# A change to a kernel

A Trainium2 kernel in raw Bass. Each change is traced through the code before it is run; then its result is given, and at the end why.

## The inputs

From the reference program:

~~~python
D_MODEL = 1024
BATCH = 1
SEQ = 512
DEPTH = 1
GLA_HEADS = 4
GLA_DK = D_MODEL // 2
GLA_DV = D_MODEL
GLA_GATE_RANK = 16
GLA_TAU = 16.0
GLA_CHUNK = 64
DSA_HEADS = 8
DSA_HEAD_DIM = 128
DSA_LATENT = 256
IDX_HEADS = 8
IDX_DIM = 64
DSA_TOPK = 256
Q_BLOCK = 128
PEER_HEADS = 8
PEER_NKEYS = 128
PEER_NEXPERTS = PEER_NKEYS * PEER_NKEYS
PEER_DKEY = 256
PEER_TOPK = 16
PEER_TOKEN_BLOCK = 128
NORM_EPS = 1e-6
IN_SIZES = (GLA_DK, GLA_DK, GLA_DV, GLA_DV, GLA_GATE_RANK,
            DSA_HEADS * DSA_HEAD_DIM, DSA_LATENT, IDX_HEADS * IDX_DIM, IDX_DIM, IDX_HEADS,
            D_MODEL, D_MODEL)
IN_TOTAL = sum(IN_SIZES)
DEPTH_2 = 2
N_MIXERS = 2
EXPAND = 2
D_INNER = EXPAND * D_MODEL
POOL_WINDOWS = (2, 4, 8, 16)
N_POOL_GROUPS = len(POOL_WINDOWS)
POOL_GROUP_DIM = D_INNER // N_POOL_GROUPS
SB_HEADS = 16
SB_QK_DIM = 64
SB_V_DIM = D_INNER // SB_HEADS
SB_QK_WIDTH = SB_HEADS * SB_QK_DIM
RMS_EPS = 1e-6
N_POOL_LAYERS = (DEPTH_2 + 1) // 2
N_SB_LAYERS = DEPTH_2 // 2
def setup_inputs(seed=0):
    out = dict(first_inputs(seed))
    for name, value in second_inputs(seed + 1).items():
        if name != "x":
            out[name + "_2"] = value
    return out
def setup_inputs(seed=0):
    import zlib
    import numpy as np
    out = dict(_drawn_inputs(seed))
    spreads = {}
    factors = {'gla_b_gate': 7.435,
     'gla_norm_g': 4.142,
     'dsa_kv_norm_g': 3.523,
     'norm_g_2': 3.241,
     'pool_scale_2': 5.688,
     'norm_f_2': 2.718}
    for name, (base, spread) in spreads.items():
        noise = np.random.default_rng([zlib.crc32(name.encode()), seed]).standard_normal(out[name].shape)
        drawn = base * np.exp(spread * noise) if base else spread * noise
        out[name] = __import__('jax').numpy.asarray(drawn.astype(out[name].dtype))
    for name, factor in factors.items():
        out[name] = (out[name] * factor).astype(out[name].dtype)
    return out
~~~

## The kernel

This version passes the check below. Parts that the changes do not touch are left out, as marked.

~~~python
import concourse.bass as bass
from concourse import mybir
P = 128
F32 = mybir.dt.float32
F32R = mybir.dt.float32r
BF16 = mybir.dt.bfloat16
U32 = mybir.dt.uint32
I32 = mybir.dt.int32
ACT = mybir.ActivationFunctionType
ALU = mybir.AluOpType
AX = mybir.AxisListType
S = 512
TT = S // P
D = 1024
KT = D // P
EPS = 1e-6
GH, GDK, GDV, CH = 4, 128, 256, 64
TAU = 16.0
DH, LAT, IH, IDD, TOPK = 8, 256, 8, 64, 128
PH, NK, PK = 8, 128, 16
ET = 8
NCHUNK = NK // ET
UH = 6
VEC_PARTS = (("b_ada", 48), ("norm1_g", 8), ("norm2_g", 8), ("final_norm_g", 8), ("gla_b_gate", 4),
             ("gla_norm_g", 8), ("dsa_kv_norm_g", 2), ("norm_g0", 8), ("norm_g1", 8), ("norm_f", 8),
             ("pool_scale", 16))
TG = 32
WINDOWS = (2, 4, 8, 16)
SBH = 16
NEG = -1e30
TAKEN = -3e38
NADA = 6 * KT
W_L1, W_G, W_ZA, W_A, W_ZB, W_B, W_O = 0, 24, 40, 48, 56, 64, 72
W_Q = 80
W_U = W_Q + PH * (2 + UH)
W_TAB = W_U + 8
W_V = W_Q + 2 * PH + NK
W_POOL = W_V + NK
W_SB = W_POOL + 64
W_END = W_SB + 64
RAW, SPLIT = 4, 2
NCONST = 20
NSMALL = 16 * 3
NSEL = 75
SEL_SHIFTED = 63
SB_REGIONS = [[(0, 0, 128), (512, 128, 384)], [(128, 128, 128), (1024, 256, 256)],
              [(256, 256, 128), (896, 384, 128)], [(384, 384, 128)]]
class Steps:
    def __init__(self, sem, *names):
        self.sem, self.names = sem, names
    def at(self, turn, name):
        return len(self.names) * turn + self.names.index(name) + 1
def lin_halves(first, count):
    return [("lin", w, part) for w in range(first, first + count) for part in range(2)]
def schedule_gla():
    main = []
    for h in range(GH):
        fill = lin_halves(W_G + 4 * h, 4)
        main += [("prep", h), *fill[0:3], ("attn", h), fill[3], ("kv", h, 0), ("kv", h, 1), fill[4], ("kv", h, 2),
                 fill[5], ("kv", h, 3), fill[6], ("o", h), fill[7], ("ms", h)]
    side = [("mask", 0)]
    for tt in range(1, TT):
        side += [("idx", tt, h) for h in range(IH)] + [("fill", tt)]
        side += [("top", tt, r) for r in range(TOPK // 8)] + [("mask", tt)]
    share = [2 if item[0] == "idx" else 1 for item in side]
    out, done = [("ckv",)], 0
    for n, item in enumerate(main):
        out.append(item)
        while done < len(side) and sum(share[:done + 1]) * len(main) <= sum(share) * (n + 1):
            out.append(side[done])
            done += 1
    return out
def schedule_dsa():
    fill = lin_halves(W_ZA, 2 * KT)
    out = [("ga", n) for n in range(KT)] + fill[:2] + [("qlat", 0)]
    done = 2
    for i in range(DH * TT + 1):
        if i < DH * TT:
            out.append(("score", i))
        if i % TT == TT - 1 and i // TT + 1 < DH:
            out.append(("qlat", i // TT + 1))
        if done < len(fill):
            out.append(fill[done])
            done += 1
        if i >= 1:
            out.append(("pt", i - 1))
            if i % TT == 0:
                out += [("out", i // TT - 1), ("oval", i // TT - 1)]
    return out
def build(nc, io):
    base = 16512
    def sb(name, shape, dt, kb):
        return nc.alloc_sbuf_tensor_at(name, shape, dt, offset=base + int(kb * 1024))
    xT = sb("xT", [P, KT, S], F32, 0)
    ah = sb("ah", [P, KT, S], F32R, 16)
    al = sb("al", [P, KT, S], F32R, 32)
    raw = [sb(f"raw{i}", [P, D], F32, 48 + 4 * i) for i in range(RAW)]
    wh = [sb(f"wh{i}", [P, D], F32R, 64 + 4 * i) for i in range(SPLIT)]
    wl = [sb(f"wl{i}", [P, D], F32R, 72 + 4 * i) for i in range(SPLIT)]
    cpos = [80.0]
    def const(name, shape, dt=F32):
        n = 1
        for d in shape[1:]:
            n *= d
        size = n * (2 if dt == BF16 else 4)
        t = sb(name, shape, dt, cpos[0])
        cpos[0] += (size + 31) // 32 * 32 / 1024
        return t
    ident = const("ident", [P, P])
    ones = const("ones", [P, P])
# ... lines 111 to 164 left out
    bh = sb("bh", [P, KT, S], F32R, 137)
    bl = sb("bl", [P, KT, S], F32R, 153)
    qlat = sb("qlat", [P, 2, S], F32, 169)
# ... lines 168 to 203 left out
    ch = sb("ch", [P, KT, S], F32R, 89)
    cl = sb("cl", [P, KT, S], F32R, 105)
    dh = sb("dh", [P, KT, S], F32R, 121)
    dl = sb("dl", [P, KT, S], F32R, 137)
# ... lines 208 to 213 left out
    SW = 1280
# ... lines 215 to 224 left out
    psum = nc.alloc_psum_tensor("psum", [P, 8, S], F32)
# ... lines 226 to 229 left out
    gate_table = nc.dram_tensor("gate_table", (S // TG, P, NK * TG), F32, kind="Internal").ap()
    act_table = nc.dram_tensor("act_table", (NK, P, S), F32, kind="Internal").ap()
    sem = nc.alloc_semaphore
# ... lines 233 to 239 left out
    tile_done = sem("tile_done")
    evacuated = sem("evacuated")
# ... lines 242 to 251 left out
    GP = Steps(sem("gla_pe"), "gate", "attn", "ket", "kv0", "kv1", "kv2", "kv3", "o", "ms")
    GA = Steps(sem("gla_act"), "abs", "exp", "ln", "eb", "enb", "ekd", "ket", "sq0", "sq1", "lnms", "rstd")
    GD = Steps(sem("gla_dve"), "min", "logalpha", "cumsum", "dif", "qd", "ki", "ke", "attn",
               *[f"s{c}" for c in range(1, 8)], "og0", "og1", "y0", "y1")
    CP = Steps(sem("ckv_pe"), "ms", "iw", "ckvn")
    CA = Steps(sem("ckv_act"), "sq0", "sq1", "ln", "rstd", "n0", "n1")
    CD = Steps(sem("ckv_dve"), "c0", "c1", "iw")
    idx_mm, idx_relu, idx_acc = sem("idx_mm"), sem("idx_relu"), sem("idx_acc")
    top_step = sem("top_step")
    ga_hi, ga_lo = sem("ga_hi"), sem("ga_lo")
    uk_here = [sem("uk_here0"), sem("uk_here1")]
    DP_q, DP_s, DP_t, DP_o, DP_v = sem("qlat_mm"), sem("logit_mm"), sem("probT_mm"), sem("olat_mm"), sem("oval_mm")
    DA_q, DA_e, DA_n, DA_o, DA_v = sem("qlat_out"), sem("prob_exp"), sem("prob_norm"), sem("olat_out"), sem("oval_out")
    DD = Steps(sem("dsa_dve"), "bias", "logit", "max", "inv")
    pT_out = sem("probT_out")
    y_step, y_hi, y_lo = sem("y_step"), sem("y_hi"), sem("y_lo")
    db_hi, db_lo = sem("dsaout_hi"), sem("dsaout_lo")
    pq_out, ps_mm = sem("pq_out"), sem("ps_mm")
    sel = sem("sel_step")
    sel_exp = sem("sel_exp")
    sT_mm, sT_step = sem("slotT_mm"), sem("slotT_step")
    HOT = Steps(sem("hot_step"), "key1", "key2", "gates")
    table_mm, table_out = sem("table_mm"), sem("table_out")
    table_stored = [sem("table_stored0"), sem("table_stored1")]
    act_stored = [sem(f"act_stored{j}") for j in range(4)]
    chunk_here = [sem("chunk_here0"), sem("chunk_here1")]
    e_mul, e_hi, e_lo = sem("e_mul"), sem("e_hi"), sem("e_lo")
    pl_step, pl_hi, pl_lo = sem("pool_step"), sem("pool_hi"), sem("pool_lo")
    pw_y, pw_hi, pw_lo = sem("pooly"), sem("pooly_hi"), sem("pooly_lo")
    SB = {name: sem("sb_" + name) for name in ("qk", "cum", "o",
                                               "abs", "exp", "ln", "hi", "a", "yhi", "zabs", "zexp", "zln", "zsig",
                                               "lb", "lo", "mask", "losplit", "sum", "amask", "zlog", "silu", "y", "ylo")}
    def groups(eng, count, body):
        if count == 1:
            body(0)
        else:
            with eng.Fori(0, count) as g:
                body(g)
    def item_of(table, index):
        return table[bass.ds(index, 1), :, :].rearrange("a p n -> p (a n)")
    PL_END, n = [], 0
    for half in range(2):
        for t in range(8):
            n += 2 * half + t // 4 + 1 + 3
            PL_END.append(n)
    SEQ_G, SEQ_D = schedule_gla(), schedule_dsa()
    block_cm = nc.Block()
    block = block_cm.__enter__()
    lin_segments = [("w_in", 0, W_L1, W_A), ("w_branch_a", 0, W_A, W_ZB), ("w_in", W_A, W_ZB, W_B),
                    ("w_branch_b", 0, W_B, W_O), ("w_out", 0, W_O, W_Q)]
    @block.sync
    def _(sp):
        def load(table, first, count, w, width=D):
            def four(g):
                for j in range(RAW):
                    sp.wait_ge(weights_split, w + 4 * g + j - RAW + 1)
                    sp.dma_start(raw[j][:, 0:width], item_of(table, first + 4 * g + j)).then_inc(raw_here[j], 16)
            groups(sp, count // RAW, four)
        sp.dma_start(cb[:, :], io["c"].broadcast_to([P, D])).then_inc(c_here, 16)
        for i in range(4):
            sp.dma_start(ada_first[:, i, :, :], io["w_ada"][4 * i:4 * i + 4].rearrange("t p n -> p t n"))\
                .then_inc(ada_first_here[i], 16)
        for j in range(RAW):
            sp.dma_start(raw[j][:, :], item_of(io["w_in"], j)).then_inc(raw_here[j], 16)
        load(io["w_in"], RAW, W_A - RAW, RAW)
        for name, first, w, end in lin_segments[1:]:
            load(io[name], first, end - w, w)
        with sp.Fori(0, PH) as h:
            for t in range(2 + UH):
                table, at = (io["peer_w_q"], 2 * h + t) if t < 2 else (io["peer_u"], UH * h + t - 2)
                sp.wait_ge(weights_split, W_Q + (2 + UH) * h + t - RAW + 1)
                sp.dma_start(raw[t % RAW][:, :], item_of(table, at)).then_inc(raw_here[t % RAW], 16)
        load(io["peer_u"], PH * UH, NK - PH * UH, W_U)
        load(io["peer_v"], 0, NK, W_V)
        for half in range(2):
            w = W_POOL + 32 * half
            load(io["pool_w_in"], 16 * half, 16, w)
            load(io["pool_w"], 8 * half, 8, w + 16, width=D // 2)
            load(io["pool_w_out"], 8 * half, 8, w + 24)
        for half in range(2):
            w = W_SB + 32 * half
            load(io["sb_w_in"], 24 * half, 24, w)
            load(io["sb_w_out"], 8 * half, 8, w + 24)
    @block.gpsimd
    def _(pool):
        steps = [
            pool.memset(ident[:, :], 0.0), pool.memset(ones[:, :], 1.0), pool.memset(strict[:, :], 1.0),
            pool.memset(block_causal[:, :], 1.0), pool.memset(neg[:, :], NEG),
            pool.memset(chunk_start[:, :], 1.0), pool.memset(zero[:, :], 0.0), pool.memset(eps[:, :], EPS),
            pool.memset(one[:, :], 1.0),
            pool.iota(iota_row[:, :], pattern=[[1, P]], base=0, channel_multiplier=0,
                      allow_small_or_imprecise_dtypes=True),
            pool.iota(iota16[:, :], pattern=[[1, PK]], base=0, channel_multiplier=0,
                      allow_small_or_imprecise_dtypes=True),
            pool.iota(relpos[:, :], pattern=[[1, 896]], base=-384, channel_multiplier=-1,
                      allow_small_or_imprecise_dtypes=True),
        ]
        for ins in steps:
            ins.then_inc(const_pool, 1)
        n = len(steps)
        pool.wait_ge(const_pool, n)
        for ins in (
            pool.affine_select(out=ident[:, :], in_=ident[:, :], compare_op=ALU.not_equal, fill=1.0, base=0,
                               pattern=[[-1, P]], channel_multiplier=1),
            pool.affine_select(out=strict[:, :], in_=strict[:, :], compare_op=ALU.is_gt, fill=0.0, base=0,
                               pattern=[[1, P]], channel_multiplier=-1),
            pool.affine_select(out=block_causal[:, :], in_=block_causal[:, :], compare_op=ALU.is_ge, fill=0.0,
                               base=0, pattern=[[1, P]], channel_multiplier=-1),
            pool.memset(chunk_start[:, :].rearrange("p (c t) -> p c t", t=CH)[:, :, 0:1], 0.0),
        ):
            ins.then_inc(const_pool, 1)
        pool.wait_ge(const_pool, n + 4)
        pool.memset(block_causal[0:CH, CH:P], 0.0).then_inc(const_pool, 1)
        pool.tensor_tensor(trilr[:, :], ones[:, :], strict[:, :], ALU.subtract).then_inc(const_pool, 1)
        pool.wait_ge(const_pool, n + 6)
        pool.tensor_tensor(trilr[:, :], trilr[:, :].bitcast(F32), ident[:, :], ALU.subtract).then_inc(const_pool, 1)
        pool.tensor_tensor(onesr[:, :], ones[:, :], zero[:, 0:1].broadcast_to([P, P]), ALU.add)\
            .then_inc(const_pool, 1)
        assert n + 8 == NCONST
        def split(w, j, g, width, first=False):
            s = j % SPLIT
            pool.wait_ge(raw_here[j], 16 * (g + 1))
            if not first:
                pool.wait_ge(tile_done, w - SPLIT + 1)
            pool.tensor_tensor(wh[s][:, 0:width], raw[j][:, 0:width], zero[:, 0:1].broadcast_to([P, width]),
                               ALU.add).then_inc(split_step, 1)
            pool.wait_ge(split_step, w + 1)
            pool.tensor_tensor(wl[s][:, 0:width], raw[j][:, 0:width], wh[s][:, 0:width].bitcast(F32),
                               ALU.subtract).then_inc(weights_split, 1)
        for j in range(RAW):
            split(j, j, 0, D, first=j < SPLIT)
        for w, count, width in [(RAW, W_POOL + 16 - RAW, D), (W_POOL + 16, 8, D // 2), (W_POOL + 24, 24, D),
                                (W_POOL + 48, 8, D // 2), (W_POOL + 56, W_END - W_POOL - 56, D)]:
            with pool.Fori(0, count // RAW) as g:
                for j in range(RAW):
                    split(w + 4 * g + j, j, w // 4 + g, width)
    @block.tensor
    def _(pe):
        def products(out, whi, wlo, ahi, alo, start, stop):
            pe.matmul(out, whi, ahi, start=start, stop=False, skip_group_check=True)
            pe.matmul(out, whi, alo, start=False, stop=False, skip_group_check=True)
            return pe.matmul(out, wlo, ahi, start=False, stop=stop, skip_group_check=True)
        def lin(w, j, hi, lo, k0=0, kt=KT, free=True, part=None, ready=None):
            if part != 1:
                pe.wait_ge(weights_split, w + 1)
                if free:
                    pe.wait_ge(evacuated, w - 3)
            s = j % SPLIT
            ks = range(kt) if part is None else range(kt // 2 * part, kt // 2 * (part + 1))
            for k in ks:
                if ready is not None:
                    pe.wait_ge(ready[0], ready[1] + k + 1)
                cols = slice(P * k, P * k + P)
                mm = products(acc[j], wh[s][:, cols], wl[s][:, cols], hi[:, k0 + k, :], lo[:, k0 + k, :],
                              k == 0, k == kt - 1)
            if part != 0:
                mm.then_inc(tile_done, 1)
        def lin_start(w, hi, lo, sem, base, free=True):
            for j in range(4):
                lin(w + j, j, hi, lo, free=free, ready=(sem, base) if j == 0 else None)
        def lin_loop(w, count, hi, lo):
            def four(g):
                for j in range(4):
                    lin(w + 4 * g + j, j, hi, lo)
            groups(pe, count // 4, four)
        def lin_tokens(w, turns, hi, lo):
            def turn(g):
                for j in range(4):
                    pe.wait_ge(weights_split, w + 4 * g + j + 1)
                    if j == 0:
                        pe.wait_ge(evacuated, w + 4 * g)
# ... lines 423 to 437 left out
        def norm(o):
            for k in range(KT):
                pe.wait_ge(nsq_done, KT * o + k + 1)
                pe.matmul(aux[0], ones[:, :], nsq[:, k % 2, :], start=k == 0, stop=k == KT - 1)\
                    .then_inc(nmm_done, 1)
        pe.wait_ge(const_pool, NCONST)
        norm(0)
        lin_start(0, ah, al, nlo_done, 0, free=False)
# ... lines 446 to 449 left out
        for item in SEQ_G:
# ... lines 451 to 490 left out
            elif kind == "kv":
                h, t = item[1:]
                if t == 0:
                    pe.wait_ge(GA.sem, GA.at(h, "ket"))
                    pe.wait_ge(GD.sem, GD.at(h, "attn"))
                    if h:
                        pe.wait_ge(GA.sem, GA.at(h - 1, "rstd"))
# ... lines 498 to 525 left out
            elif kind == "idx":
# ... lines 527 to 530 left out
                else:
                    pe.wait_ge(evacuated, W_G)
                    pe.wait_ge(CD.sem, CD.at(0, "iw"))
                rows = slice(IDD * (h % 2), IDD * (h % 2) + IDD)
                pe.matmul(aux[3][:, 0:P * (tt + 1)], iq[rows, h // 2, P * tt:P * tt + P],
                          ik[rows, 0:P * (tt + 1)], start=True, stop=True).then_inc(idx_mm, 1)
        for item in SEQ_D:
# ... lines 538 to 546 left out
            elif kind == "qlat":
# ... lines 548 to 551 left out
                elif h == 0:
                    pe.wait_ge(GA.sem, GA.at(GH - 1, "rstd"))
                    pe.wait_ge(idx_relu, 3 * IH)
                    pe.wait_ge(evacuated, W_ZA)
                for c in range(2):
                    mm = pe.matmul(aux[2 + c], uk[:, h % 2, P * c:P * c + P], qk[:, h, :], start=True, stop=True)
# ... lines 558 to 580 left out
            elif kind == "out":
                h = item[1]
                pe.wait_ge(pT_out, TT * (h + 1))
                if h + 1 < DH:
                    pe.wait_ge(DA_q, h + 2)
                for c in range(2):
                    for b in range(TT):
                        mm = pe.matmul(aux[2 + c][:, P * b:S], ckvn[:, b, P * c:P * c + P], pT[:, b, P * b:S],
                                       start=b == 0, stop=b == TT - 1, skip_group_check=True)
                mm.then_inc(DP_o, 1)
            elif kind == "oval":
                h = item[1]
                pe.wait_ge(DA_o, h + 1)
                for c in range(2):
                    mm = pe.matmul(aux[2], uv[:, h % 2, c, :], olat[:, c, :], start=c == 0, stop=c == 1)
                mm.then_inc(DP_v, 1)
        lin_loop(W_ZB, 8, ah, al)
        pe.wait_ge(db_lo, KT)
        lin_loop(W_B, 8, bh, bl)
        lin_start(W_O, ah, al, y_lo, 0)
        lin_loop(W_O + 4, 4, ah, al)
        norm(1)
        for h in range(PH):
            w = W_Q + (2 + UH) * h
            for t in range(3):
                lin(w + t, t, ah, al, ready=(nlo_done, KT) if h == t == 0 else None)
            for side in range(2):
                pe.wait_ge(evacuated, w + side + 1)
                if h >= 2:
                    pe.wait_ge(sel, NSEL * (h - 2) + 24)
                for t in range(TT):
                    mm = pe.matmul(aux[2 * (h % 2) + side][:, P * t:P * t + P], pq[:, h % 2, side, P * t:P * t + P],
                                   keys[:, side, :], start=True, stop=True)
                mm.then_inc(ps_mm, 1)
            for t in range(3, 2 + UH):
                lin(w + t, t % 4, ah, al)
        lin_loop(W_U, 4, ah, al)
        pe.wait_ge(sel, NSEL * PH)
        for part in range(3):
            for t in range(TT):
                mm = pe.transpose(aux[part][:, P * t:P * t + P], slots[:, part, t, :], ident[:, :])
            mm.then_inc(sT_mm, 1)
        lin_loop(W_U + 4, 4, ah, al)
        pe.wait_ge(sT_step, 8)
        def table(g, first):
            for b in range(8):
                lin(W_TAB + 8 * g + b, b % 4, ah, al)
# ... lines 628 to 640 left out
        lin_loop(W_V - 8, 8, ah, al)
        def experts(g, first=False, last=False):
            for e in range(2 * ET):
                v = W_V + 2 * ET * g + e
# ... lines 645 to 649 left out
                for d in range(KT):
                    cols = slice(P * d, P * d + P)
                    mm = products(psum[:, (d + 4) % 8, :], wh[e % 2][:, cols], wl[e % 2][:, cols], eh[:, e % 4, :],
                                  el[:, e % 4, :], first and e == 0, last and e == 2 * ET - 1)
                mm.then_inc(tile_done, 1)
        experts(0, first=True)
        with pe.Fori(1, NCHUNK // 2 - 1) as g:
            experts(g)
        experts(NCHUNK // 2 - 1, last=True)
        norm(2)
        norm(3)
        for half in range(2):
            w = W_POOL + 32 * half
            lin_start(w, ah, al, nlo_done, 2 * KT)
            lin_loop(w + 4, 12, ah, al)
            for n in range(8):
                if n % 4 == 0:
                    pe.wait_ge(pl_lo, 8 * half + n + 4)
                lin(w + 16 + n, n % 4, ch, cl, k0=n // 4 * 4, kt=4)
            pe.wait_ge(pw_lo, 8 * half + 8)
            lin_loop(w + 24, 8, dh, dl)
        norm(4)
        def scores(i):
            hd = i % 8
            rows = slice(64 * (hd % 2), 64 * (hd % 2) + 64)
            q, k = sqk[rows, hd // 2, :], sqk[rows, 4 + hd // 2, :]
            if i:
                pe.wait_ge(SB["lo"], i)
            for b in range(TT):
                for at, c0, n in SB_REGIONS[b]:
                    mm = pe.matmul(aux3[:, at:at + n], k[:, P * b:P * b + P], q[:, c0:c0 + n],
                                   start=True, stop=True, skip_group_check=True)
            mm.then_inc(SB["qk"], 1)
        for half in range(2):
            w = W_SB + 32 * half
            lin_start(w, ah, al, nlo_done, 3 * KT)
            lin_loop(w + 4, 4, ah, al)
            pe.wait_ge(evacuated, w + 8)
            scores(8 * half)
            lin_tokens(w + 8, 2, ah, al)
            pe.wait_ge(evacuated, w + 16)
            for hd in range(8):
# ... lines 692 to 695 left out
                if i:
                    pe.wait_ge(SB["sum"], i)
                plan = [(trilr, b, b) for b in range(TT)] + [(onesr, b, c) for b in range(TT) for c in range(b + 1, TT)]
                sums = []
# ... lines 700 to 707 left out
                for n, (mat, src, to, m) in enumerate(sums):
                    mm = pe.matmul(acc3[:, to:to + m], mat[:, :], src, start=banks[n] not in banks[:n],
                                   stop=banks[n] not in banks[n + 1:], skip_group_check=True)
                mm.then_inc(SB["cum"], 1)
                pe.wait_ge(weights_split, w + 16 + hd + 1)
                pe.wait_ge(evacuated, w + 16 + hd)
                s = hd % SPLIT
                for kk in range(KT):
                    cols = slice(P * kk, P * kk + P)
                    mm = products(acc[0], wh[s][:, cols], wl[s][:, cols], ah[:, kk, :], al[:, kk, :],
                                  kk == 0, kk == KT - 1)
                mm.then_inc(tile_done, 1)
                pe.wait_ge(SB["amask"], i + 1)
                if i:
                    pe.wait_ge(SB["y"], i)
                for b in range(TT):
                    for at, c0, n in SB_REGIONS[b]:
                        mm = pe.matmul(aux[3][:, c0:c0 + n], sv[:, b, P * hd:P * hd + P], sa[:, at:at + n],
                                       start=at == 0, stop=b == TT - 1, skip_group_check=True)
                mm.then_inc(SB["o"], 1)
            pe.wait_ge(SB["ylo"], 8 * half + 8)
            lin_loop(w + 24, 8, ch, cl)
        norm(5)
    @block.scalar
    def _(act):
        def evac(w, j, dst, func=ACT.Copy, done=None, scale=1.0):
            act.wait_ge(tile_done, w + 1 if done is None else done)
            act.activation(dst, acc[j], func, scale=scale).then_inc(evacuated, 1)
        def evac_loop(w, count, dst, func=ACT.Copy, scale=1.0):
            def four(g):
                for j in range(4):
                    evac(w + 4 * g + j, j, dst[:, bass.ds(4 * g + j, 1), :].rearrange("p a n -> p (a n)"), func,
                         scale=scale)
            if count == 4:
                for j in range(4):
                    evac(w + j, j, dst[:, j, :], func, scale=scale)
            else:
                groups(act, count // 4, four)
        def evac_tokens(w, turns, dst):
            for g in range(turns):
                for j in range(4):
                    evac(w, j, dst[:, j, S * g:S * g + S], done=w + 4 * g + 4)
        def log_exp():
            act.preload_act_table_set("natural_log_exp_and_others")
        def inverse_root(log, out, total, count, log_done, turn, done):
            act.activation(log, total, ACT.Ln, scale=1.0 / count, bias=eps[:, :]).then_inc(log_done, 1)
            act.wait_ge(log_done, turn)
            act.activation(out, log, ACT.Exp, scale=-0.5).then_inc(done, 1)
        def norm(o, ready, base, split=None, shift=None, per=1):
            for k in range(KT):
                act.wait_ge(ready, base if ready is xin_here else base + per * (k + 1))
                if k >= 2 or o:
                    act.wait_ge(nmm_done, KT * o + k - 1)
                act.activation(nsq[:, k % 2, :], xT[:, k, :], ACT.Square).then_inc(nsq_done, 1)
            act.wait_ge(nmm_done, KT * o + KT)
            inverse_root(nlog[:, :], nrs[:, :], aux[0], D, nln_done, o + 1, ninv_done)
            if shift is not None:
                act.wait_ge(ada_done, split + 1)
            if split is not None:
                for k in range(KT):
                    act.wait_ge(nxn_done, KT * split + k + 1)
                    act.activation(ah[:, k, :], nxn[:, k % 2, :], ACT.Identity,
                                   bias=zero[:, 0:1] if shift is None else shift[:, k:k + 1]).then_inc(nhi_done, 1)
        act.dma_start(xT[:, :, :], io["x"]).then_inc(xin_here, 16)
        for dst, name in ((vec, "vec"), (gwu, "gla_w_gate_up"), (keys, "peer_sub_keys")):
# ... lines 773 to 782 left out
        for w, dst in enumerate(outs):
            evac(w, w % 4, dst, done=w // 4 * 4 + 4 if 12 <= w < 20 else None)
            if w < 16:
                act.wait_ge(ada_used, 16 + 2 * max(w - 2, 0))
# ... lines 787 to 789 left out
        for item in SEQ_G:
            kind = item[0]
            if kind == "ckv":
                act.wait_ge(evacuated, 4)
                for k in range(2):
                    act.activation(gt1[:, k, :], ckv[:, k, :], ACT.Square).then_inc(CA.sem, 1)
                act.wait_ge(CP.sem, CP.at(0, "ms"))
                inverse_root(nlog[:, :], nrs[:, :], aux[0], LAT, CA.sem, CA.at(0, "ln"), CA.sem)
                act.wait_ge(CP.sem, CP.at(0, "ckvn"))
                for b in range(2):
                    act.activation(ckvn[:, 2 * b:2 * b + 2, :].rearrange("p a n -> p (a n)"), psum[:, 5 + b, :],
                                   ACT.Copy).then_inc(CA.sem, 1)
            elif kind == "lin":
                w, part = item[1:]
                h, r = divmod(w - W_G, 4)
                if part == 0 or r == 0:
                    continue
                if r == 1:
                    for n in range(2):
                        evac(w - 1 + n, (w - 1 + n) % 4, gr[:, 2 * h + n, :], ACT.Silu)
                    log_exp()
                else:
                    act.wait_ge(GD.sem, GD.at(h, "ke"))
                    evac(w, w % 4, qk[:, 2 * h + r - 2, :])
            elif kind == "prep":
                h = item[1]
                act.wait_ge(GP.sem, GP.at(h, "gate"))
                if h:
                    act.wait_ge(GD.sem, GD.at(h - 1, "y1"))
                act.activation(gt1[:, 0, :], aux[0], ACT.Abs, bias=VEC["gla_b_gate"][:, h:h + 1])\
                    .then_inc(GA.sem, 1)
                act.wait_ge(GA.sem, GA.at(h, "abs"))
                act.activation(gt1[:, 0, :], gt1[:, 0, :], ACT.Exp, scale=-1.0).then_inc(GA.sem, 1)
                act.wait_ge(GA.sem, GA.at(h, "exp"))
                act.activation(gt1[:, 0, :], gt1[:, 0, :], ACT.Ln, bias=one[:, :]).then_inc(GA.sem, 1)
                act.wait_ge(GD.sem, GD.at(h, "cumsum"))
                act.activation(geb[:, :], gb[:, :], ACT.Exp, scale=1.0 / TAU).then_inc(GA.sem, 1)
                act.activation(gki[:, :], gb[:, :], ACT.Exp, scale=-1.0 / TAU).then_inc(GA.sem, 1)
                act.wait_ge(GD.sem, GD.at(h, "dif"))
                act.activation(gke[:, :], gke[:, :], ACT.Exp, scale=1.0 / TAU).then_inc(GA.sem, 1)
            elif kind == "attn":
                h = item[1]
                act.wait_ge(GP.sem, GP.at(h, "ket"))
# ... lines 833 to 838 left out
            elif kind == "ms":
                h = item[1]
                act.wait_ge(GP.sem, GP.at(h, "ms"))
                inverse_root(gki[:, :], gke[:, :], aux[2], GDV, GA.sem, GA.at(h, "lnms"), GA.sem)
            elif kind == "idx":
# ... lines 844 to 848 left out
                    act.wait_ge(idx_acc, i - 1)
                act.activation(rel[:, i % 2, 0:n], aux[3][:, 0:n], ACT.Relu, scale=IDD ** -0.5).then_inc(idx_relu, 1)
        def load_head(h):
            act.dma_start(uk[:, h % 2, :], io["dsa_w_uk"][h]).then_inc(uk_here[h % 2], 16)
            act.dma_start(uv[:, h % 2, :, :], io["dsa_w_uv"][h]).then_inc(uk_here[h % 2], 16)
        act.wait_ge(GD.sem, GD.at(GH - 1, "y1"))
        load_head(0)
        load_head(1)
        for item in SEQ_D:
            kind = item[0]
            if kind == "ga":
                n = item[1]
                act.activation(bh[:, n, :], gr[:, n, :], ACT.Copy).then_inc(ga_hi, 1)
            elif kind == "lin":
                w, part = item[1:]
                if w < W_A and part and w % 2:
                    act.wait_ge(ga_lo, w - W_ZA + 1)
                    for n in (w - 1, w):
                        evac(n, n % 4, gr[:, n - W_ZA, :], ACT.Sigmoid)
                    log_exp()
            elif kind == "qlat":
                h = item[1]
                act.wait_ge(DP_q, h + 1)
                for c in range(2):
                    ins = act.activation(qlat[:, c, :], aux[2 + c], ACT.Copy)
                ins.then_inc(DA_q, 1)
            elif kind == "score":
                i = item[1]
                n = P * (i % TT + 1)
                act.wait_ge(DD.sem, DD.at(i, "max"))
                act.activation(prob[:, i % 2, 0:n], prob[:, i % 2, 0:n], ACT.Exp, bias=rowstat[:, 0, i:i + 1],
# ... lines 880 to 897 left out
        for n in range(KT):
            act.activation(bh[:, n, :], qk[:, n, :], ACT.Copy).then_inc(db_hi, 1)
        evac_loop(W_ZB, 8, zb, ACT.Sigmoid)
        for n in range(KT):
# ... lines 902 to 904 left out
        norm(1, evacuated, W_O, split=1, shift=shift2)
        def gelu(w, bank, u, j, turn, first=False):
            if not first:
                act.wait_ge(act_stored[j], 16 * turn)
            evac(w, bank, act_out[:, j, :], ACT.Gelu)
            act.wait_ge(evacuated, w + 1)
            act.dma_start(item_of(act_table, u), act_out[:, j, :]).then_inc(act_stored[j], 16)
        for h in range(PH):
            for side in range(2):
# ... lines 914 to 916 left out
                if h >= 2:
                    act.wait_ge(ps_mm, 2 * (h - 2) + side + 1)
                evac(w, w % 4, pq[:, h % 2, side, :])
            for t in range(UH):
# ... lines 921 to 927 left out
        U_TAB = PH * UH + 8
        def load_acts(half, c):
            act.dma_start(act_in[:, half, :, :], act_table[bass.ds(ET * c, ET)].rearrange("e p n -> p e n"))\
                .then_inc(chunk_here[half], 16)
        def load_gates(half, c):
            act.dma_start(gt[:, half, :, :],
                          gate_table.rearrange("g p (c n) -> c p g n", c=NCHUNK)[bass.ds(c, 1)]
                          .rearrange("a p g n -> p (a g) n")).then_inc(chunk_here[half], 16)
# ... lines 936 to 939 left out
        load_acts(1, 1)
        def table(g, first):
            for b in range(8):
                gelu(W_TAB + 8 * g + b, b % 4, U_TAB + 8 * g + b, b % 4, U_TAB // 4 + 2 * g + b // 4)
# ... lines 944 to 957 left out
        for u in range(NK - 8, NK):
# ... lines 959 to 963 left out
            gelu(W_V - NK + u, u % 4, u, u % 4, u // 4)
        def experts(g, first=False, last=False):
            for half in range(2):
                for e in range(ET * half, ET * half + ET):
# ... lines 968 to 977 left out
        experts(0, first=True)
# ... lines 979 to 982 left out
        norm(2, evacuated, W_V, per=NK // KT)
        norm(3, nout_done, 0, split=2)
        for half in range(2):
            w = W_POOL + 32 * half
            act.wait_ge(evacuated, w)
            for n in range(8):
# ... lines 989 to 993 left out
                act.wait_ge(pl_step, PL_END[i])
                act.activation(ch[:, n, :], um[:, n % 2, :], ACT.Copy).then_inc(pl_hi, 1)
            evac_loop(w + 8, 8, zs, ACT.Silu)
            for n in range(8):
                act.wait_ge(evacuated, w + 17 + n)
                act.activation(dh[:, n, :], um[:, n % 2, :], ACT.Copy).then_inc(pw_hi, 1)
        log_exp()
        norm(4, evacuated, W_SB - 8, split=3)
        def y_high(i):
            act.wait_ge(SB["y"], i + 1)
            act.activation(ch[:, i % 8, :], sy[:, :], ACT.Copy).then_inc(SB["yhi"], 1)
        for half in range(2):
            w = W_SB + 32 * half
# ... lines 1007 to 1009 left out
            for hd in range(-1, 8):
# ... lines 1011 to 1025 left out
                if hd >= 0:
                    act.wait_ge(SB["sum"], i + 1)
                    if i:
                        act.wait_ge(SB["o"], i)
# ... lines 1030 to 1053 left out
    def _(dve):
        def tt(out, a, b, op):
            return dve.tensor_tensor(out, a, b, op)
        def stt(out, a, s, b, op0, op1):
            return dve.scalar_tensor_tensor(out=out, in0=a, scalar=s, in1=b, op0=op0, op1=op1)
        def norm(o, gain, split=None, shift=None, dst=None, out=0):
            dve.wait_ge(ninv_done, o + 1)
            for k in range(KT + 1):
                if split is None:
                    if k < KT:
                        stt(dst[:, k, :], xT[:, k, :], gain[:, k:k + 1], nrs[:, :], ALU.mult, ALU.mult)\
                            .then_inc(nout_done, 1)
                    continue
                if k < KT:
                    if k >= 2:
                        dve.wait_ge(nlo_done, KT * split + k - 1)
                    stt(nxn[:, k % 2, :], xT[:, k, :], gain[:, k:k + 1], nrs[:, :], ALU.mult, ALU.mult)\
                        .then_inc(nxn_done, 1)
                if k:
                    dve.wait_ge(nhi_done, KT * split + k)
                    stt(al[:, k - 1, :], nxn[:, (k - 1) % 2, :], zero[:, 0:1] if shift is None else shift[:, k - 1:k],
                        ah[:, k - 1, :].bitcast(F32), ALU.add, ALU.subtract).then_inc(nlo_done, 1)
        dve.wait_ge(csil_done, 1)
        def modulate(tile, n):
            dve.tensor_tensor_reduce(out=tile, in0=tile, in1=cb[:, :], scale=1.0, scalar=0.0, op0=ALU.mult,
                                     op1=ALU.add, accum_out=ada_sum[:, n:n + 1]).then_inc(ada_used, 1)
        def modulation(a, z, turn):
            dve.wait_ge(ada_used, z)
            tt(ada[:, a:z], ada_sum[:, a:z], VEC["b_ada"][:, a:z], ALU.add).then_inc(ada_done, 1)
            dve.wait_ge(ada_done, turn)
# ... lines 1084 to 1106 left out
        def chain(ins):
            top[0] += 1
            ins.then_inc(top_step, 1)
            dve.wait_ge(top_step, top[0])
        for item in SEQ_G:
            kind = item[0]
            if kind == "ckv":
# ... lines 1114 to 1118 left out
                dve.tensor_scalar(iwn[:, :, :], aux[3].rearrange("p (t n) -> p t n", t=TT)[:, :, 32:32 + IH],
                                  IH ** -0.5, None, ALU.mult).then_inc(CD.sem, 1)
                dve.wait_ge(CD.sem, CD.at(0, "c1"))
                dve.memset(gat[:, :, :], 0.0).then_inc(const_vec, 1)
                dve.wait_ge(const_vec, 7)
                dve.wait_ge(evacuated, W_G)
            elif kind == "prep":
                h = item[1]
# ... lines 1127 to 1145 left out
            elif kind == "attn":
                h = item[1]
                dve.wait_ge(GP.sem, GP.at(h, "attn"))
                dve.copy_predicated(gat[:, :, :], block_causal[:, :].bitcast(U32).unsqueeze(1).broadcast_to([P, TT, P]),
                                    aux[1].rearrange("p (t n) -> p t n", t=TT)).then_inc(GD.sem, 1)
            elif kind == "kv":
                h, t = item[1:]
                dve.wait_ge(GP.sem, GP.at(h, f"kv{t}"))
                for c in range(2 * t, min(2 * t + 2, 7)):
                    new = aux[2 - c % 2][:, 0:GDV]
# ... lines 1156 to 1161 left out
            elif kind == "ms":
                h = item[1]
                dve.wait_ge(GA.sem, GA.at(h, "rstd"))
                dve.wait_ge(evacuated, W_G + 4 * h + 2)
                for v in range(2):
                    stt(gt1[:, v, :], aux[1 - v], VEC["gla_norm_g"][:, 2 * h + v:2 * h + v + 1], gke[:, :],
# ... lines 1168 to 1192 left out
            elif kind == "mask":
                t = item[1]
                n = P * (t + 1)
                if t == 0:
                    chain(dve.memset(maskneg[:, 0, 0:P], 0.0))
                else:
                    chain(dve.tensor_scalar(maskneg[:, t, 0:n], score[:, 0:n], -1e38, NEG, ALU.is_ge, ALU.mult))
                chain(dve.copy_predicated(maskneg[:, t, P * t:P * t + P], strict[:, :].bitcast(U32), neg[:, :]))
        for item in SEQ_D:
            kind = item[0]
            if kind == "ga":
                n = item[1]
                dve.wait_ge(ga_hi, n + 1)
                tt(bl[:, n, :], gr[:, n, :], bh[:, n, :].bitcast(F32), ALU.subtract).then_inc(ga_lo, 1)
            elif kind == "lin":
                w, part = item[1:]
                if w >= W_A and part:
                    n = w - W_A
                    if n == 0:
                        dve.wait_ge(evacuated, W_A)
                    dve.wait_ge(tile_done, w + 1)
                    tt(gr[:, n, :], acc[w % 4], gr[:, n, :], ALU.mult).then_inc(evacuated, 1)
            elif kind == "score":
                i = item[1]
                h, t = divmod(i, TT)
                n = P * (t + 1)
                if i:
                    dve.wait_ge(DD.sem, DD.at(i - 1, "logit"))
                stt(tneg[:, 0:n], relpos[:, 384 - P * t:384 - P * t + n], 2.0 ** -(h + 1), maskneg[:, t, 0:n],
                    ALU.mult, ALU.add).then_inc(DD.sem, 1)
                dve.wait_ge(DD.sem, DD.at(i, "bias"))
                dve.wait_ge(DP_s, i + 1)
# ... lines 1225 to 1241 left out
        for n in range(KT):
            dve.wait_ge(db_hi, n + 1)
            tt(bl[:, n, :], qk[:, n, :], bh[:, n, :].bitcast(F32), ALU.subtract).then_inc(db_lo, 1)
        dve.wait_ge(evacuated, W_B)
        for n in range(KT + 1):
            if n < KT:
# ... lines 1248 to 1260 left out
        for h in range(PH):
            n = [NSEL * h]
            def step(ins):
                n[0] += 1
                return ins.then_inc(sel, 1)
            def settle():
                dve.wait_ge(sel, n[0])
            pairs = [(side, t) for side in range(2) for t in range(TT)]
            scores = [psum[:, 4 + 2 * (h % 2) + side, :] for side in range(2)]
            dve.wait_ge(ps_mm, 2 * h + 2)
            for side, t in pairs:
                step(dve.max(topv[:, side, t, 0:8], scores[side][:, P * t:P * t + P]))
# ... lines 1273 to 1331 left out
        for part in range(2):
            dve.wait_ge(sT_mm, part + 1)
            dve.tensor_copy(slotT[:, part, :], aux[part]).then_inc(sT_step, 1)
        dve.wait_ge(sT_mm, 3)
        dve.tensor_copy(gpart[:, 0, :], aux[2]).then_inc(sT_step, 1)
        for part in range(2):
            dve.wait_ge(sT_step, 3 + 2 * part)
            dve.tensor_copy(gp16[:, part, :], gpart[:, part, :]).then_inc(sT_step, 1)
            dve.wait_ge(sT_step, 4 + 2 * part)
            tt(gpart[:, part + 1, :], gpart[:, part, :], gp16[:, part, :], ALU.subtract).then_inc(sT_step, 1)
        dve.wait_ge(sT_step, 7)
        dve.tensor_copy(gp16[:, 2, :], gpart[:, 2, :]).then_inc(sT_step, 1)
        dve.wait_ge(sT_step, 8)
        def one_hots(g, first):
            iota8 = iota_row[:, :].unsqueeze(1).broadcast_to([P, 8, P])
            for b in range(8):
# ... lines 1348 to 1388 left out
        for half in range(2):
            w = W_POOL + 32 * half
            for n in range(8):
# ... lines 1392 to 1411 left out
                dve.wait_ge(pl_hi, i + 1)
                tt(cl[:, n, :], m, ch[:, n, :].bitcast(F32), ALU.subtract).then_inc(pl_lo, 1)
            dve.wait_ge(evacuated, w + 16)
            for n in range(8):
                m = um[:, n % 2, :]
                dve.wait_ge(tile_done, w + 17 + n)
                stt(m, acc[n % 4], VEC["pool_scale"][:, 8 * half + n:8 * half + n + 1], zs[:, n, :], ALU.mult, ALU.mult)\
                    .then_inc(evacuated, 1)
                dve.wait_ge(pw_hi, 8 * half + n + 1)
                tt(dl[:, n, :], m, dh[:, n, :].bitcast(F32), ALU.subtract).then_inc(pw_lo, 1)
            for n in range(8):
                dve.wait_ge(tile_done, w + 25 + n)
                tt(xT[:, n, :], acc[n % 4], xT[:, n, :], ALU.add).then_inc(evacuated, 1)
        norm(4, VEC["norm_g1"], split=3)
        def y_low(i):
            dve.wait_ge(SB["yhi"], i + 1)
            tt(cl[:, i % 8, :], sy[:, :], ch[:, i % 8, :].bitcast(F32), ALU.subtract).then_inc(SB["ylo"], 1)
        diag = strict[:, :].unsqueeze(1).broadcast_to([P, TT, P])
        for half in range(2):
            w = W_SB + 32 * half
            for hd in range(-1, 8):
                i = 8 * half + hd
                n = i + 1
                if hd >= 0:
                    dve.wait_ge(SB["cum"], i + 1)
                    tt(slb[i % 2][:, :], acc3, slb[i % 2][:, :], ALU.add).then_inc(SB["sum"], 1)
                if hd < 7:
                    dve.wait_ge(SB["ln"], n + 1)
# ... lines 1440 to 1459 left out
                if hd >= 0:
# ... lines 1461 to 1466 left out
                    if i:
                        dve.wait_ge(SB["ylo"], i)
                    tt(sy[:, :], aux[3], zs[:, 1, :], ALU.mult).then_inc(SB["y"], 1)
            y_low(8 * half + 7)
# ... lines 1471 to 1475 left out
def _tiles(w):
    k, n = w.shape[0] // 128, w.shape[1] // 128
    return w.reshape(k, 128, n, 128).transpose(2, 1, 0, 3).reshape(n, 128, k * 128)
def _token_tiles(w):
    n = w.shape[1] // 512
    return w.reshape(4, 2, 128, n, 512).transpose(3, 0, 2, 1, 4).reshape(4 * n, 128, 1024)
def _columns(v):
    return v.reshape(-1, 128).T
# ... lines 1484 to 1531 left out
def kernel(**inputs):
# ... lines 1533 to 1537 left out
    for name, a in _layout({k: _np.asarray(v) for k, v in inputs.items()}).items():
        a = _np.ascontiguousarray(a)
        arrays[f"in_{name}"] = a
        io[name] = nc.dram_tensor(f"in_{name}", a.shape, mybir.dt.from_np(a.dtype), kind="ExternalInput").ap()
    io["out"] = nc.dram_tensor("out", (128, 8, 512), F32, kind="ExternalOutput").ap()
# ... lines 1543 to 1547 left out
~~~

## The check

Each version is built for the chip and then run in the instruction-level simulator with its race detector on. The run must end, and the outputs must be finite and agree with the reference within bounds. A version can fail by a data race, a semaphore race, a deadlock, NaN or inf, wrong values, a read of memory that it has not written, or a refusal by the build. The simulator fills memory that was never written with NaN and refuses most reads of bytes that still belong to an earlier tile. The race detector takes semaphore waits and drains, with what follows from them, as order. Queue order serves between TensorE's matmuls and transposes, except in the row-tile case below; on another engine it does not order a compute instruction's write after an earlier compute instruction's read, whatever the distance. It also counts as data races, when nothing orders them, two engines on one PSUM bank and 32-partition quadrant, reads included; two matmuls from different row tiles of one tiling mode into one bank and quadrant; and two Pool instructions in which different Q7 cores both read or both write the same 16 partitions, the cores being counted from each operand's start partition. A wait on an engine's compute instruction covers its earlier compute instructions. Most reads of SBUF or PSUM bytes last written under another tensor's name are refused, padding included.

## Change 1, to the kernel above

~~~diff
--- before.py
+++ after.py
@@ -39,6 +39,7 @@
 W_SB = W_POOL + 64
 W_END = W_SB + 64
 RAW, SPLIT = 4, 2
+PARTS = 4
 NCONST = 20
 NSMALL = 16 * 3
 NSEL = 75
@@ -50,14 +51,15 @@
         self.sem, self.names = sem, names
     def at(self, turn, name):
         return len(self.names) * turn + self.names.index(name) + 1
-def lin_halves(first, count):
-    return [("lin", w, part) for w in range(first, first + count) for part in range(2)]
+def lin_parts(first, count):
+    return [("lin", w, part) for w in range(first, first + count) for part in range(PARTS)]
 def schedule_gla():
     main = []
     for h in range(GH):
-        fill = lin_halves(W_G + 4 * h, 4)
-        main += [("prep", h), *fill[0:3], ("attn", h), fill[3], ("kv", h, 0), ("kv", h, 1), fill[4], ("kv", h, 2),
-                 fill[5], ("kv", h, 3), fill[6], ("o", h), fill[7], ("ms", h)]
+        fill = iter(lin_parts(W_G + 4 * h, 4))
+        for item, parts in ((("prep", h), 5), (("attn", h), 2), (("kv", h, 0), 1), (("kv", h, 1), 1), (("kv", h, 2), 1),
+                            (("kv", h, 3), 1), (("o", h), 2), (("ms", h), 3)):
+            main += [item] + [next(fill) for _ in range(parts)]
     side = [("mask", 0)]
     for tt in range(1, TT):
         side += [("idx", tt, h) for h in range(IH)] + [("fill", tt)]
@@ -71,22 +73,24 @@
             done += 1
     return out
 def schedule_dsa():
-    fill = lin_halves(W_ZA, 2 * KT)
-    out = [("ga", n) for n in range(KT)] + fill[:2] + [("qlat", 0)]
-    done = 2
+    fill = lin_parts(W_ZA, 2 * KT)
+    out = [("ga", n) for n in range(KT)] + fill[:PARTS] + [("qlat", 0)]
+    fill = fill[PARTS:]
     for i in range(DH * TT + 1):
         if i < DH * TT:
             out.append(("score", i))
         if i % TT == TT - 1 and i // TT + 1 < DH:
             out.append(("qlat", i // TT + 1))
-        if done < len(fill):
-            out.append(fill[done])
-            done += 1
+        out += fill[:1]
         if i >= 1:
             out.append(("pt", i - 1))
-            if i % TT == 0:
-                out += [("out", i // TT - 1), ("oval", i // TT - 1)]
-    return out
+        if i >= 1 and i % TT == 0:
+            out.append(("out", i // TT - 1))
+        out += fill[1:2]
+        fill = fill[2:]
+        if i >= 1 and i % TT == 0:
+            out.append(("oval", i // TT - 1))
+    return out + fill
 def build(nc, io):
     base = 16512
     def sb(name, shape, dt, kb):
@@ -266,7 +270,7 @@
     pT_out = sem("probT_out")
     y_step, y_hi, y_lo = sem("y_step"), sem("y_hi"), sem("y_lo")
     db_hi, db_lo = sem("dsaout_hi"), sem("dsaout_lo")
-    pq_out, ps_mm = sem("pq_out"), sem("ps_mm")
+    ps_mm = sem("ps_mm")
     sel = sem("sel_step")
     sel_exp = sem("sel_exp")
     sT_mm, sT_step = sem("slotT_mm"), sem("slotT_step")
@@ -277,7 +281,7 @@
     chunk_here = [sem("chunk_here0"), sem("chunk_here1")]
     e_mul, e_hi, e_lo = sem("e_mul"), sem("e_hi"), sem("e_lo")
     pl_step, pl_hi, pl_lo = sem("pool_step"), sem("pool_hi"), sem("pool_lo")
-    pw_y, pw_hi, pw_lo = sem("pooly"), sem("pooly_hi"), sem("pooly_lo")
+    pw_hi, pw_lo = sem("pooly_hi"), sem("pooly_lo")
     SB = {name: sem("sb_" + name) for name in ("qk", "cum", "o",
                                                "abs", "exp", "ln", "hi", "a", "yhi", "zabs", "zexp", "zln", "zsig",
                                                "lb", "lo", "mask", "losplit", "sum", "amask", "zlog", "silu", "y", "ylo")}
@@ -392,19 +396,19 @@
             pe.matmul(out, whi, alo, start=False, stop=False, skip_group_check=True)
             return pe.matmul(out, wlo, ahi, start=False, stop=stop, skip_group_check=True)
         def lin(w, j, hi, lo, k0=0, kt=KT, free=True, part=None, ready=None):
-            if part != 1:
+            if not part:
                 pe.wait_ge(weights_split, w + 1)
                 if free:
                     pe.wait_ge(evacuated, w - 3)
             s = j % SPLIT
-            ks = range(kt) if part is None else range(kt // 2 * part, kt // 2 * (part + 1))
+            ks = range(kt) if part is None else range(kt // PARTS * part, kt // PARTS * (part + 1))
             for k in ks:
                 if ready is not None:
                     pe.wait_ge(ready[0], ready[1] + k + 1)
                 cols = slice(P * k, P * k + P)
                 mm = products(acc[j], wh[s][:, cols], wl[s][:, cols], hi[:, k0 + k, :], lo[:, k0 + k, :],
                               k == 0, k == kt - 1)
-            if part != 0:
+            if part in (None, PARTS - 1):
                 mm.then_inc(tile_done, 1)
         def lin_start(w, hi, lo, sem, base, free=True):
             for j in range(4):
@@ -595,8 +599,8 @@
                     mm = pe.matmul(aux[2], uv[:, h % 2, c, :], olat[:, c, :], start=c == 0, stop=c == 1)
                 mm.then_inc(DP_v, 1)
         lin_loop(W_ZB, 8, ah, al)
-        pe.wait_ge(db_lo, KT)
-        lin_loop(W_B, 8, bh, bl)
+        lin_start(W_B, bh, bl, db_lo, 0)
+        lin_loop(W_B + 4, 4, bh, bl)
         lin_start(W_O, ah, al, y_lo, 0)
         lin_loop(W_O + 4, 4, ah, al)
         norm(1)
@@ -666,8 +670,8 @@
                 if n % 4 == 0:
                     pe.wait_ge(pl_lo, 8 * half + n + 4)
                 lin(w + 16 + n, n % 4, ch, cl, k0=n // 4 * 4, kt=4)
-            pe.wait_ge(pw_lo, 8 * half + 8)
-            lin_loop(w + 24, 8, dh, dl)
+            lin_start(w + 24, dh, dl, pw_lo, 8 * half)
+            lin_loop(w + 28, 4, dh, dl)
         norm(4)
         def scores(i):
             hd = i % 8
@@ -725,8 +729,10 @@
                         mm = pe.matmul(aux[3][:, c0:c0 + n], sv[:, b, P * hd:P * hd + P], sa[:, at:at + n],
                                        start=at == 0, stop=b == TT - 1, skip_group_check=True)
                 mm.then_inc(SB["o"], 1)
-            pe.wait_ge(SB["ylo"], 8 * half + 8)
-            lin_loop(w + 24, 8, ch, cl)
+            pe.wait_ge(evacuated, w + 24)
+            pe.wait_ge(SB["sum"], 8 * half + 8)
+            lin_start(w + 24, ch, cl, SB["ylo"], 8 * half)
+            lin_loop(w + 28, 4, ch, cl)
         norm(5)
     @block.scalar
     def _(act):
@@ -802,13 +808,13 @@
             elif kind == "lin":
                 w, part = item[1:]
                 h, r = divmod(w - W_G, 4)
-                if part == 0 or r == 0:
+                if part < PARTS - 1:
                     continue
                 if r == 1:
                     for n in range(2):
                         evac(w - 1 + n, (w - 1 + n) % 4, gr[:, 2 * h + n, :], ACT.Silu)
                     log_exp()
-                else:
+                elif r > 1:
                     act.wait_ge(GD.sem, GD.at(h, "ke"))
                     evac(w, w % 4, qk[:, 2 * h + r - 2, :])
             elif kind == "prep":
@@ -861,7 +867,7 @@
                 act.activation(bh[:, n, :], gr[:, n, :], ACT.Copy).then_inc(ga_hi, 1)
             elif kind == "lin":
                 w, part = item[1:]
-                if w < W_A and part and w % 2:
+                if w < W_A and part == PARTS - 1 and w % 2:
                     act.wait_ge(ga_lo, w - W_ZA + 1)
                     for n in (w - 1, w):
                         evac(n, n % 4, gr[:, n - W_ZA, :], ACT.Sigmoid)
@@ -1206,7 +1212,7 @@
                 tt(bl[:, n, :], gr[:, n, :], bh[:, n, :].bitcast(F32), ALU.subtract).then_inc(ga_lo, 1)
             elif kind == "lin":
                 w, part = item[1:]
-                if w >= W_A and part:
+                if w >= W_A and part == PARTS - 1:
                     n = w - W_A
                     if n == 0:
                         dve.wait_ge(evacuated, W_A)
~~~

### Trace

1. The diff, hunk by hunk.
 - `PARTS = 4` is added. `lin_halves` becomes `lin_parts`, giving four parts per weight tile.
 - `schedule_gla`: 16 parts per head, spread 5,2,1,1,1,1,2,3 after prep, attn, kv0..kv3, o, ms.
 - `schedule_dsa`: 64 parts, 4 up front, then two per turn. The second goes between `out` and `oval`.
 - Semaphores `pq_out` and `pw_y` are removed.
 - `lin`: first-part test, k range and `tile_done` test changed (acc banks, wh/wl).
 - W_B: the wait on `db_lo` KT becomes per-k waits through `lin_start` (bh/bl, acc[0]).
 - Pool w+24: the same with `pw_lo` (dh/dl).
 - SB w+24: waits on `evacuated` and `SB["sum"]`, then per-k `ylo` (ch/cl).
 - ACT and DVE `lin` items now act on part `PARTS - 1`.

2. `lin` arithmetic. kt = 8, so `kt // PARTS` = 2, and parts 0..3 cover k 0-1, 2-3, 4-5, 6-7. `start` is `k == 0` (part 0) and `stop` is `k == kt - 1` (part 3). `if not part` holds for None and 0, so unsplit calls still wait. `part in (None, PARTS - 1)` gives one `tile_done` per tile. The kt=4 calls pass part None and take `range(kt)`. Could another group clear the bits of acc[j] between parts? The printed GLA and DSA items write aux banks only, and tiles are not interleaved with one another. The interleaved groups lie in other banks, and the Trainium skill's PSUM page says `first_mm` clears only its own bank. The accumulation holds.

3. GLA list. 5+2+1+1+1+1+2+3 = 16 = 4 tiles × 4, so `next(fill)` never runs dry. Head h with w0 = W_G+4h: after prep w0 p0-3, w1 p0; after attn w1 p1-2; after kv0 w1 p3; after kv1, kv2, kv3 w2 p0, p1, p2; after o w2 p3, w3 p0; after ms w3 p1-3.

4. ACT in that list. At w1 p3 it evacuates w0 and w1, waiting for `tile_done`. Ahead of w1 p3 PE has attn and kv0; kv0 waits for GA "ket" and GD "attn", both from the earlier attn item, plus the previous head's rstd. No loop. DVE `ms` waits `evacuated >= W_G + 4 * h + 2`, supplied by the w1 item, four main items and more before ms. For h=0 that is 26, and ACT reaches 26 after kv0. For r == 0 the new `elif r > 1` leaves out the evacuation, as the old `r == 0` skip did.

5. w3 is now evacuated after ACT's own ms work. Does PE starve? Next head's w0 waits `evacuated >= w - 3` = W_G+4h+1, w1 waits +2, w2 +3, w3 +4. The last is met by the w3 evacuation, which stands in the list before the next prep. Its own gate, GD "ke" of head h, comes from an earlier item. For h=3, PE's first `qlat` waits `evacuated >= W_ZA` = 40, reached at the last GLA item. ACT's evacuation of w3 precedes its wait on `y1`, which needs rstd and 38 only. Closed.

6. Side items move. The main list grows from 64 to 96, with total share 1 + 3·34 = 103. Second side item: 3·96 = 288 ≤ 103(n+1) gives n = 2; PE there waits W_G and "iw", both from earlier work. The last idx has cumulative share 85, n = 79, before the last ms at n = 92. At n = 95 the test is 103·96 ≤ 103·96, so every side item is emitted. Top rounds and the last mask with cumulative share 99..103 now follow the last ms (formerly 102 and 103). ACT passes `y1` and writes bh meanwhile. Could those rounds touch bytes under bh or uk? The score allocation is in left-out lines. The printed mask reads `score[:, 0:n]`, and it followed ms in the old list too, as did one top round. The added rounds are of the same kind; nothing printed gives them a new buffer.

7. DSA list. 64 − 4 = 60 parts remain, two per i, so i = 0..29 take all and the final `fill` is empty. Tile n ≥ 1 finishes at remaining index 4n − 1, i = 2n − 1, the second slot of an odd turn. ACT evacuates 40 and 41 at i = 1, up to 46 and 47 at i = 13. DVE begins with tile 48 at i = 15 after `evacuated >= W_A` = 48. PE's tile 48 waits 45, tile 51 waits 48. The last, 55, ends at i = 29, before the last out/oval.

8. The part between `out` and `oval`: PE runs out(h), a part, then waits DA_o(h). ACT's out item precedes its oval item and, at i = 4, 8, …, that part is part 1 of a tile, at which neither ACT nor DVE acts. `out` waits `DA_q` h+2, given by the qlat one turn earlier. All engines walk one list with dependencies pointing back, so no cycle appears. The PE lines 538 to 546 that call `lin` are left out.

9. W_B. `lin_start(W_B, bh, bl, db_lo, 0)`: j=0 waits `db_lo >= k + 1`, values 1..8. DVE waits `db_hi >= n + 1`, writes bl[n], then increments, so k=0 finds bh[0] and bl[0], k=7 both index 7. Tiles j=1..3 follow the wait of 8 in PE's stream. acc[0]: `evacuated >= 61` covers tile 60, its last user. `lin_loop(W_B + 4, 4)` waits 65..68, from DVE after `tile_done` 65 and on.

10. Pool. The removed `pw_lo` 8 wait also implied all evacuations to w+24. Now j=0 waits w+21: acc[0] was last tile w+20, whose `stt` raises the count to w+21. Tiles w+21..w+23 lie in acc[1..3], still read by DVE perhaps, but other banks. j=1 comes after `pw_lo >= 8 * half + 8`, so all are read. dh[k] is ordered through `pw_hi`, then `pw_lo`. In half 1, ACT writes dh[0] after `evacuated >= w + 17`, which needs later PE tiles than the half 0 reads.

11. SB. acc[0] holds the gate tile; PE itself reuses it per head after `evacuated >= w + 16 + hd`, so w+24 releases the eighth. acc3 is declared in left-out lines, yet its DVE reader is `tt(slb..., acc3, ...)` with `sum`; 8·half + 8 covers the eighth. Both precede y in the pipeline, so neither blocks. `ylo` follows `yhi` per head: k=0 waits 8·half+1, k=7 waits 8·half+8, issued by `y_low(8 * half + 7)`. ch[0] of the next half is rewritten only after PE's later "o".

12. Removed names. No printed line uses `pq_out` or `pw_y`. The pq path waits on `evacuated` (`w + side + 1`), and the pool path on `pw_hi`/`pw_lo`. Nothing loses a wait.

13. Weighing: no fault was found. The riskiest new access is PE's early write of acc[0] at the SB w+24 tile while y of the last head is pending, closed by `pe.wait_ge(evacuated, w + 24)`, with `sum` guarding acc3. Left-out lines that consume `part`, and the score placement, carry the remaining risk. The forecast is a pass.

Verdict before the run: it passes the check (chance of passing: 89 in 100).

### Result

The version passed the check.

## Why change 1 passed

A near version failed with a data race:

~~~text
PsumBankConflict: PSUM bank conflict (core 0): Activation READ(psum) and the earlier PE WRITE(psum) both use PSUM bank 0, partitions 0-31, and nothing orders them: the earlier instruction is PE instruction #12831 and engine Activation is only synchronized with PE instructions through #12819.
Prior Instruction I-10468 :  PE Matmult out=[dt.float32@psum_set:[[4096, 128], [1, 512]]] in=[dt.float32r@cl_149_set+512:[[4096, 128], [1, 512]], dt.float32r@wh0_56_set+128:[[1024, 128], [1, 128]]] start_tensor_calc=False stop_tensor_calc=False tile_size=(128, 128) tile_position=(0, 0) 
[cut]
~~~

From that version to this one:

~~~diff
--- before.py
+++ after.py
@@ -730,4 +730,6 @@
                                        start=at == 0, stop=b == TT - 1, skip_group_check=True)
                 mm.then_inc(SB["o"], 1)
+            pe.wait_ge(evacuated, w + 24)
+            pe.wait_ge(SB["sum"], 8 * half + 8)
             lin_start(w + 24, ch, cl, SB["ylo"], 8 * half)
             lin_loop(w + 28, 4, ch, cl)
~~~

The easiest place to break is the first output tile of each SB half. The eight gate tiles w+16 to w+23 all use `acc[0]`, not four banks in turn. The wait inside `lin`, `evacuated >= w - 3`, becomes w+21 for tile w+24, so it releases only the first five of them. The old `SB["ylo"]` wait for `8 * half + 8` also covered the last gate's reader. The per-k form asks only `8 * half + 1` at k=0.

The near version lacked the two waits. Its message shows a PE write to PSUM bank 0 with `cl` at +512 and `wh0` at +128, which is k=1 of this tile, unordered with an Activation read of bank 0. The read is likely ACT's work on the last head's gate tile; the message does not print it and those ACT lines are left out. The deciding rule is the checker's: two engines on one bank and quadrant need an order. The PSUM skill page states the same hazard for the chip.

`pe.wait_ge(evacuated, w + 24)` restores that order. The `SB["sum"]` wait guards DVE's read of `acc3`. Whether `acc3` touches bank 0 is not printed, and a version with only one of the two waits was not run.

At W_B and in the pool half, `acc[0]` rotates by four, so the wait inside `lin` is enough.

The trace in hindsight. The forecast was right. Step 11 decided it: it noted that `acc[0]` serves every head's gate tile and closed the reuse with w+24, and step 13 named that access as the riskiest. It did not work out that the wait inside `lin` reaches only w+21, which is why the added line is needed. The list counts recount: 16 parts per head, 96 main items, share 103, last `ms` at 92, last DSA part at i = 29. Step 6 (the score buffer), step 8 (PE's `lin` call) and step 11 (the place of `acc3`, and who reads the gate) rested on left-out lines. The pass settles those doubts for the simulator only.

To carry over. When one wait for a whole operand is split into waits per k, list which PSUM banks the old wait also released, and recount `evacuated` wherever tiles reuse one bank instead of rotating over four.
